# A change to a kernel

A Trainium2 kernel in raw Bass. Each change is traced through the code before it is run; then its result is given, and at the end why.

## The inputs

From the reference program:

~~~python
D_MODEL = 1024
BATCH = 1
SEQ = 512
DEPTH = 2
GRID_W = 64
CTX_LEN = 256
HEAD_DIM = 64
ATT_HEADS = (D_MODEL // 2) // HEAD_DIM
ATT_KV_HEADS = ATT_HEADS // 4
ATT_GROUP = ATT_HEADS // ATT_KV_HEADS
ATT_WIDTH = ATT_HEADS * HEAD_DIM
KV_WIDTH = ATT_KV_HEADS * HEAD_DIM
WINDOW = 128
BLOCK = 128
ROPE_BASE = 10000.0
RWKV_HEADS = (D_MODEL // 2) // HEAD_DIM
RWKV_WIDTH = RWKV_HEADS * HEAD_DIM
DECAY_LORA = 64
ICLR_LORA = 64
GATE_LORA = 128
MLP_HIDDEN = 4 * D_MODEL
N_EVEN = (DEPTH + 1) // 2
N_ODD = DEPTH // 2
NORM_EPS = 1e-6
GN_EPS = 64e-5
ATT_SPLITS = (ATT_WIDTH, KV_WIDTH, KV_WIDTH)
RWKV_SPLITS = (RWKV_WIDTH, RWKV_WIDTH, RWKV_WIDTH, DECAY_LORA, DECAY_LORA, ICLR_LORA, ICLR_LORA, GATE_LORA)
ATT_IN_WIDTH = ATT_WIDTH + 2 * KV_WIDTH
RWKV_IN_WIDTH = 3 * RWKV_WIDTH + 2 * DECAY_LORA + 2 * ICLR_LORA + GATE_LORA
AB_IN_WIDTH = ATT_IN_WIDTH + RWKV_IN_WIDTH
MIX_WIDTH = ATT_WIDTH + RWKV_WIDTH
F32 = jnp.float32
_drawn_inputs = setup_inputs
def setup_inputs(seed: int = 0) -> dict:
    key = jax.random.key(seed)
    ks = jax.random.split(key, 26)
    D = D_MODEL
    def nrm(k, shape, s):
        return jax.random.normal(k, shape, F32) * s
    return {
        'x': nrm(ks[0], (BATCH, SEQ, D), 1.0),
        'c': nrm(ks[1], (BATCH, D), 1.0),
        'ctx': nrm(ks[2], (BATCH, CTX_LEN, D), 1.0),
        'c_ctx': nrm(ks[3], (D,), 1.0),
        'mod_w': nrm(ks[4], (DEPTH, D, 6 * D), 0.5 * D ** -0.5),
        'mod_b': nrm(ks[5], (DEPTH, 6 * D), 0.02),
        'norm_g': 1.0 + nrm(ks[6], (DEPTH, 4, D), 0.02),
        'mlp_w1': nrm(ks[7], (DEPTH, D, MLP_HIDDEN), D ** -0.5),
        'mlp_w2': nrm(ks[8], (DEPTH, MLP_HIDDEN, D), MLP_HIDDEN ** -0.5),
        'ab_w_in': nrm(ks[9], (N_EVEN, D, AB_IN_WIDTH), D ** -0.5),
        'ab_w_out': nrm(ks[10], (N_EVEN, MIX_WIDTH, D), MIX_WIDTH ** -0.5),
        'att_sink': nrm(ks[11], (N_EVEN, ATT_HEADS), 0.5),
        'rwkv_mu': jax.random.uniform(ks[12], (N_EVEN, RWKV_IN_WIDTH), F32, 0.0, 1.0),
        'rwkv_w0': nrm(ks[13], (N_EVEN, 2, RWKV_WIDTH), 0.5),
        'rwkv_w2': nrm(ks[14], (N_EVEN, 2, DECAY_LORA, RWKV_WIDTH), 0.5 * DECAY_LORA ** -0.5),
        'rwkv_a0': nrm(ks[15], (N_EVEN, 2, RWKV_WIDTH), 0.5),
        'rwkv_a2': nrm(ks[16], (N_EVEN, 2, ICLR_LORA, RWKV_WIDTH), 0.5 * ICLR_LORA ** -0.5),
        'rwkv_g2': nrm(ks[17], (N_EVEN, GATE_LORA, RWKV_WIDTH), GATE_LORA ** -0.5),
        'rwkv_kk': 0.85 + nrm(ks[18], (N_EVEN, RWKV_WIDTH), 0.05),
        'rwkv_ka': 1.0 + nrm(ks[19], (N_EVEN, RWKV_WIDTH), 0.05),
        'rwkv_rk': nrm(ks[20], (N_EVEN, RWKV_HEADS, HEAD_DIM), 0.1),
        'rwkv_ln_w': 1.0 + nrm(ks[21], (N_EVEN, RWKV_WIDTH), 0.02),
        'rwkv_ln_b': nrm(ks[22], (N_EVEN, RWKV_WIDTH), 0.02),
        'conv_w_in': nrm(ks[23], (N_ODD, D, 3 * D), D ** -0.5),
        'conv_w': nrm(ks[24], (N_ODD, 3, D), 3.0 ** -0.5),
        'conv_w_out': nrm(ks[25], (N_ODD, D, D), D ** -0.5),
    }
def setup_inputs(seed=0):
    import zlib
    import numpy as np
    out = dict(_drawn_inputs(seed))
    spreads = {}
    factors = {'norm_g': 2.715,
     'att_sink': 64.0,
     'rwkv_w2': 2.894,
     'rwkv_kk': 61.21,
     'rwkv_ka': 2.758,
     'rwkv_ln_w': 38.814,
     'rwkv_ln_b': 34.924}
    for name, (base, spread) in spreads.items():
        noise = np.random.default_rng([zlib.crc32(name.encode()), seed]).standard_normal(out[name].shape)
        drawn = base * np.exp(spread * noise) if base else spread * noise
        out[name] = __import__('jax').numpy.asarray(drawn.astype(out[name].dtype))
    for name, factor in factors.items():
        out[name] = (out[name] * factor).astype(out[name].dtype)
    return out
~~~

## The kernel

This version passes the check below. Parts that the changes do not touch are left out, as marked.

~~~python
_PRM = [("modb0", 48), ("modb1", 48), ("g00", 8), ("g01", 8), ("g02", 8), ("g03", 8), ("g10", 8), ("g11", 8),
        ("g12", 8), ("g13", 8), ("mu", 15), ("w0", 8), ("a0", 8), ("kk", 4), ("ka", 4), ("rk", 4), ("lnw", 4),
        ("lnb", 4), ("cw", 24), ("sink", 8), ("c", 16)]
_CST = [("ident", 128), ("ones", 128), ("onesh", 128), ("scan", 768), ("upper", 64), ("upper_eq", 64), ("lower", 64),
        ("lvl1", 64), ("lvl1t", 64), ("eye64", 64), ("lvl", 5 * 64)]
_CSA = [("rot", 128), ("sel", 512), ("cos", 512), ("sin", 512), ("band_lo", 128), ("band_hi", 128)]
def _columns(table):
    at, out = 0, {}
    for name, n in table:
        out[name] = (at, n)
        at += n
    return out, at
# ... lines 13 to 39 left out
def build(nc, A):
# ... lines 41 to 45 left out
    MUL, ADD, SUB, MAX, MIN = ALU.mult, ALU.add, ALU.subtract, ALU.max, ALU.min
    P = 128
    T = A["x"].shape[2]
    C = A["ctx"].shape[2]
    KT = A["x"].shape[1]
    N = C + T
# ... lines 52 to 54 left out
    HD = 64
    PAIRS = 4
    Q = 64
    G = 2 * N // P
    GD = N // P
    GC = C // P
    NBLK = A["w"].shape[0]
    S_MOD0A, S_IN, S_MOD, S_OUT, S_MLP0, S_CIN, S_COUT, S_MLP1 = 0, 8, 19, 59, 63, 95, 107, 111
# ... lines 63 to 66 left out
    top = ExitStack()
# ... lines 68 to 71 left out
    def sb(stack, name, shape, dt=F32):
        return stack.enter_context(nc.sbuf_tensor(own(name), shape, dt))
    def sems(stack, *names):
        return [stack.enter_context(nc.semaphore(own(n))) for n in names]
# ... lines 76 to 81 left out
            self.eng.wait_ge(self.sem, self.n)
    cst = sb(top, "cst", [P, NCST])
    prm = sb(top, "prm", [P, NPRM])
# ... lines 85 to 91 stand in the diff
    psum = [top.enter_context(nc.psum_tensor(f"bank{i}", [P, 1024], F32)) for i in range(4)]
    def bank(i, lo=0, hi=512):
        return psum[i // 2][:, (i % 2) * 512 + lo:(i % 2) * 512 + hi]
    def K(name, lo=0, hi=None):
        a, n = cst_at[name]
        return cst[:, a + lo:a + (n if hi is None else hi)]
# ... lines 98 to 100 left out
    def R(name, lo=0, hi=None):
        a, n = prm_at[name]
        return prm[:, a + lo:a + (n if hi is None else hi)]
    raw_loaded = sems(top, "raw_loaded0", "raw_loaded1")
    hi_ready = sems(top, "hi_ready0", "hi_ready1")
    split_ready = sems(top, "split_ready0", "split_ready1")
    mod_used = sems(top, "mod_used0", "mod_used1")
    tile_done = [sems(top, f"tile_done{s}0", f"tile_done{s}1") for s in range(2)]
    tile_free = [sems(top, f"tile_free{s}0", f"tile_free{s}1") for s in range(2)]
    def is_mod(n):
        return n < S_IN or S_MOD <= n < S_OUT
    def nth(n):
        return sum(is_mod(m) == is_mod(n) for m in range(n % 2, n + 1, 2))
# ... lines 114 to 116 left out
            def _(pool):
                for s in stack_sems:
                    pool.sem_clear(s)
    def sp_load(sp, n, up=0):
        sp.dma_start(raw[n % 2][:].rearrange("p k m -> p (k m)"), A["w"][n + up]).then_inc(raw_loaded[n % 2], 16)
    def sp_next(sp, n, up=0):
        if is_mod(n):
            sp.wait_ge(mod_used[n % 2], nth(n) + up // 2)
        else:
            sp.wait_ge(split_ready[n % 2], nth(n) + up // 2)
        sp_load(sp, n + 2, up)
    def act_hi(act, n, W, up=0):
        act.wait_ge(raw_loaded[n % 2], 16 * (n // 2 + 1) + 8 * up)
        if nth(n) > 1:
            act.wait_ge(tile_done[n % 2][1], nth(n) - 1 + up // 2)
        nc.scalar.activation(W[0][n % 2][:], raw[n % 2][:], ACT.Copy).then_inc(hi_ready[n % 2], 1)
    def pool_lo(pool, n, W, up=0):
        pool.wait_ge(hi_ready[n % 2], nth(n) + up // 2)
        nc.gpsimd.tensor_tensor(W[1][n % 2][:], raw[n % 2][:], W[0][n % 2][:].bitcast(F32), SUB)\
            .then_inc(split_ready[n % 2], 1)
    def pe_block(pe, n, W, H, up=0, tiles=2, parts=((0, None),), ready=None, start_k=0):
# ... lines 138 to 168 left out
    with ExitStack() as st:
# ... lines 170 to 172 left out
        S = sems(st, "const_in", "x_in", "csig", "cs_ready", "mod_done", "mod_ready", "sq_ready", "sq_used",
# ... lines 174 to 177 left out
        with nc.Block() as block:
            @block.sync
            def _(sp):
                sp.dma_start(prm[:], A["prm"]).then_inc(const_in, 16)
                sp_load(sp, 0)
                sp_load(sp, 1)
                with sp.Fori(0, S_IN // 2) as turn:
                    n = 2 * turn
                    for s in range(2):
                        sp_next(sp, s, n)
                sp.wait_ge(csa_in, 16)
            @block.scalar
            def _(act):
# ... lines 191 to 195 left out
                nc.scalar.activation(cs[:].rearrange("p k c -> p (k c)"), R("c"), ACT.Sigmoid).then_inc(csig, 1)
# ... lines 197 to 204 left out
                nc.scalar.activation(rst[:, 0:C], bank(3, 0, C), ACT.Sqrt, bias=small[:, 0:1], scale=1.0 / D)
                nc.scalar.activation(rst[:, C:N], bank(2), ACT.Sqrt, bias=small[:, 0:1], scale=1.0 / D)\
                    .then_inc(root_ready, 1)
                act.wait_ge(mod_ready, 2)
                for k in range(KT):
# ... lines 210 to 218 stand in the diff
            def _(pe):
                pe.wait_ge(x_in, 48)
                for k in range(KT):
                    pe.wait_ge(sq_ready, k + 1)
                    nc.tensor.matmul(bank(2), K("ones"), sq[k % 2][:, C:N], start=k == 0, stop=k == KT - 1)
                    nc.tensor.matmul(bank(3, 0, C), K("ones"), sq[k % 2][:, 0:C], start=k == 0, stop=k == KT - 1)\
                        .then_inc(sq_used if k < KT - 1 else ssum_done, 1)
                pe.wait_ge(cs_ready, 1)
                for n in range(S_IN):
                    pe.wait_ge(raw_loaded[n % 2], 16 * (n // 2 + 1))
# ... lines 229 to 233 left out
                    last.then_inc(mod_used[n % 2], 1)
            @block.vector
            def _(dve):
# ... lines 237 to 239 left out
                dve.wait_ge(csig, 1)
                link(nc.vector.tensor_tensor(cs[:].rearrange("p k c -> p (k c)"), cs[:].rearrange("p k c -> p (k c)"),
                                             R("c"), MUL))
# ... lines 243 to 252 stand in the diff
                for k in range(KT):
                    if k >= 2:
                        dve.wait_ge(hf_used, k - 1)
# ... lines 256 to 258 left out
            def _(pool):
                for k in range(KT):
                    pool.wait_ge(hhi_ready, k + 1)
                    nc.gpsimd.tensor_tensor(hT[1][:, k], hf[k % 2], hT[0][:, k].bitcast(F32), SUB)\
                        .then_inc(hf_used, 1)
    with ExitStack() as st:
# ... lines 265 to 267 left out
        S = sems(st, "mus_ready", "pad_ready", "pad_used", "base_ready", "mixed", "dve_chain")
        mus_ready, pad_ready, pad_used, base_ready, mixed, dve_chain = S
# ... lines 270 to 276 left out
        with clear_then_block(S) as block:
            @block.sync
            def _(sp):
                sp_next(sp, S_IN)
                with sp.Fori(0, (NB - 1) // 2) as turn:
                    up = 2 * turn
                    for j in range(2):
                        sp_next(sp, S_IN + 1 + j, up)
            @block.tensor
            def _(pe):
                b = lambda s, m: 2 * (2 * s + m)
                bc = lambda s, m: 2 * (2 * s + m) + 1
                both = ((b, (C, N)), (bc, (0, C)))
                for n in range(S_IN, S_IN + 2):
                    pe_block(pe, n, W, hT, parts=both[:1])
                with pe.Fori(0, (NB - 3) // 2) as turn:
                    up = 2 * turn
                    for j in range(2):
                        pe_block(pe, S_IN + 2 + j, W, hT, up=up, parts=both)
                pe_block(pe, S_MOD - 1, W, hT, tiles=1, parts=both[:1])
                pe.sem_inc(tile_done[(S_MOD - 1) % 2][1], 1)
            @block.gpsimd
            def _(pool):
                pool_lo(pool, S_IN, W)
                with pool.Fori(0, (NB - 1) // 2) as turn:
                    up = 2 * turn
                    for j in range(2):
                        pool_lo(pool, S_IN + 1 + j, W, up)
# ... lines 305 to 340 left out
            def _(dve):
# ... lines 342 to 346 left out
                dve.sem_inc(mus_ready, 1)
                for j in range(15):
# ... lines 349 to 355 left out
                    dve.sem_inc(pad_used, 1)
                    dve.wait_ge(tile_free[n % 2][m], nth(n))
                    for lo, hi in segs:
                        o = 2 * (lo > 0)
                        i = nc.vector.scalar_tensor_tensor(d[:, lo - first:hi - first], nb[j % 2][:, o + lo:o + hi],
                                                           mus[:, 1, j:j + 1], d[:, lo - first:hi - first], MUL, ADD)
# ... lines 362 to 380 stand in the diff
                    last = nc.tensor.transpose(psum[3][:, g * P:(g + 1) * P], kvT[:, 1, g * P:(g + 1) * P], K("ident"))
                last.then_inc(vt_done, 1)
                for p in range(PAIRS):
                    pe.wait_ge(ksq_ready, p + 1)
                    if p >= 2:
                        pe.wait_ge(knorm_used, p - 1)
                    for lo, hi in ((0, 512), (512, N)):
# ... lines 388 to 404 stand in the diff
                    act.wait_ge(knorm_sum, p + 1)
                    nc.scalar.activation(nrm[:, p, :], psum[1 + p % 2][:, 0:N], ACT.Sqrt).then_inc(knorm_used, 1)
                act.wait_ge(vt_done, 1)
                nc.scalar.activation(vtok[:].rearrange("p g c -> p (g c)"), psum[3][:, 0:N], ACT.Copy)
            @block.vector
            def _(dve):
                link = Chain(dve, dve_chain)
                for p in range(PAIRS):
                    if p >= 2:
                        dve.wait_ge(knorm_sum, p - 1)
                    nc.vector.tensor_scalar(kkT[:, p, :], kT[:, p, :], R("kk", p, p + 1), None, MUL)
                    link(nc.vector.tensor_scalar(sq[p % 2][:], kT[:, p, :], R("kk", p, p + 1), None, MUL))
                    nc.vector.tensor_tensor(sq[p % 2][:], sq[p % 2][:], sq[p % 2][:], MUL).then_inc(ksq_ready, 1)
                for p in range(PAIRS):
                    dve.wait_ge(knorm_used, p + 1)
# ... lines 420 to 432 stand in the diff
        kd = sb(st, "kd", [P, N])
        vS = sb(st, "vS", [P, GD, HD])
        qs = [sb(st, f"qs{i}", [P, T]) for i in range(2)]
# ... lines 436 to 439 left out
        S = sems(st, "sel_ready", "kd_done", "q_done", "rot_used", "kd_ready", "q_ready", "vs_ready", "s_done",
# ... lines 441 to 447 left out
        with nc.Fori(0, 2) as kv:
            with clear_then_block(S) as block:
                @block.scalar
                def _(act):
# ... lines 452 to 454 left out
                    nc.scalar.activation(vS[:], vtok[:, :, bass.ds(kv * HD, HD)], ACT.Copy).then_inc(vs_ready, 1)
                    act.wait_ge(kd_done, 1)
                    nc.scalar.activation(kd[:, 0:C], psum[0][:, 0:C], ACT.Copy).then_inc(sel_ready, 1)
                    def transposed(u):
# ... lines 459 to 463 left out
                        nc.scalar.activation(pt[u % 2][:, 0:w], psum[2][:, 0:w], ACT.Copy).then_inc(pt_ready, 1)
                    for u, (i, b, h) in enumerate(units):
# ... lines 466 to 469 left out
                        nc.scalar.activation(pr[u % 2][:, 0:w], psum[u % 2][:, 0:w], ACT.Exp,
                                             bias=stat[u % 2][:, 1:2], scale=HD ** -0.5,
                                             accum_out=stat[u % 2][:, 2:3])
                        nc.scalar.activation(stat[u % 2][:, 3:4], stat[u % 2][:, 4:5], ACT.Exp,
                                             bias=stat[u % 2][:, 1:2], scale=1.0).then_inc(exp_ready, 1)
# ... lines 475 to 478 left out
                def _(pe):
# ... lines 480 to 490 left out
                    def scores(u):
# ... lines 492 to 500 left out
                        at = C + js[0] * P
# ... lines 502 to 534 left out
                def _(dve):
# ... lines 536 to 542 left out
                    for i in range(2):
# ... lines 544 to 547 left out
                        dve.sem_inc(q_ready, 1)
# ... lines 549 to 584 left out
                            i = u // (2 * NQ)
                            dve.wait_ge(o_done, u + 1)
                            nc.vector.tensor_copy(attT[:, 2 * kv + i, :], bank(6 + i))
# ... lines 588 to 593 stand in the diff
    vs = sb(drw, "vs", [P, 2, N])
    AR = sb(drw, "AR", [P, G, 2, P])
    bt = sb(drw, "bt", [P, 2, N])
    kt = sb(drw, "kt", [P, 2, N])
# ... lines 598 to 602 left out
    with nc.Fori(0, PAIRS) as p:
        with ExitStack() as st:
# ... lines 605 to 608 left out
            S = sems(st, "lw_in", "lora_done", "sig_ready", "cum_ready", "exc_ready", "exp_ready", "kp_ready",
# ... lines 610 to 612 left out
            with clear_then_block(S) as block:
                @block.sync
                def _(sp):
                    sp.dma_start(lws[:], A["lw"][p]).then_inc(lw_in, 16)
                @block.tensor
                def _(pe):
                    pe.wait_ge(lw_in, 16)
                    for kind in range(2):
                        for d in range(2):
                            r = slice(d * HD, (d + 1) * HD)
                            for lo, hi in ((0, 512), (512, N)):
                                last = nc.tensor.matmul(psum[2 * kind + d][:, lo:hi], lws[r, kind, :],
                                                        lora[r, kind, lo:hi], start=True, stop=True)
                            last.then_inc(lora_done, 1)
                    pe.wait_ge(bsum_in, 1)
                    pe.wait_ge(sig_ready, 4)
                    nc.tensor.matmul(bank(0), K("onesh"), bb[:, 0, 0:T], start=True, stop=True).then_inc(bsum_done, 1)
                @block.scalar
                def _(act):
                    for kind, (dst, bias) in enumerate(((sg, "w0"), (al, "a0"))):
                        for d in range(2):
                            act.wait_ge(lora_done, 2 * kind + d + 1)
                            nc.scalar.activation(dst[:, d, :], psum[2 * kind + d][:, 0:N], ACT.Sigmoid,
                                                 bias=prm[:, bass.ds(prm_at[bias][0] + 4 * d + p, 1)])\
# ... lines 637 to 649 left out
                def _(pool):
                    pool.wait_ge(sig_ready, 4)
                    for d in range(2):
                        i = nc.gpsimd.tensor_tensor(bb[:, d, :], kkT[:, p, :], al[:, d, :], MUL)
                    i.then_inc(bb_ready, 1)
                    pool.wait_ge(cum_ready, 1)
                    nc.gpsimd.tensor_tensor(sg[:], cum[:], sg[:], SUB).then_inc(exc_ready, 1)
                @block.vector
                def _(dve):
# ... lines 659 to 661 left out
                    nc.vector.tensor_tensor_scan(cum[:, 1, :][:, ::-1], K("scan"), sg[:, 1, :][:, ::-1], 0.0, MUL,
                                                 ADD).then_inc(cum_ready, 1)
# ... lines 664 to 689 left out
                    dve.sem_inc(bsum_in, 1)
# ... lines 691 to 698 left out
        with ExitStack() as st:
            att_, btt, ktt, vtt = (sb(st, n, [P, G, P]) for n in ("at_tok", "b_tok", "k_tok", "v_tok"))
            LT, X, XT, W1, MT = (sb(st, n, [P, 2 * G, Q]) for n in ("LT", "X", "XT", "W1", "MT"))
            RBT, RKT = (sb(st, n, [P, 4 * (GD - GC), Q]) for n in ("RBT", "RKT"))
            yS = sb(st, "yS", [P, T])
            Z = sb(st, "Z", [P, 2, ND + 1, Q])
# ... lines 705 to 714 stand in the diff
            def is_lat(g):
                return g % GD >= GC
            def lat(k):
                return k - 2 * GC * (1 + k // (2 * GD))
# ... lines 719 to 726 left out
                return bank((2 * b + 1, 6 + b % 2)[c], 0, 4 * Q)
            def of_chunks(t, b):
                return t[:, 8 * b:8 * b + 8, :].rearrange("p (g c) j -> p g c j", c=2)
# ... lines 730 to 735 stand in the diff
                        if b:
                            pe.wait_ge(l_used, b)
                        for i in range(4):
                            for g in range(4 * b, 4 * b + 4):
                                src = (AR[:, g, 0, :], bt[:, g // GD, (g % GD) * P:(g % GD + 1) * P],
# ... lines 741 to 745 left out
                        for kk_, (src, tile, done, used) in enumerate(((bt, 2, pb_done, pb_used),
# ... lines 747 to 749 left out
                            for g, h, c in units(b):
                                at = 512 * h + (g - 4 * b) * P
# ... lines 752 to 758 left out
                        for g, h, c in units(b):
                            t0, at = (g % GD) * P + c * Q, (g - 4 * b) * Q
# ... lines 761 to 763 left out
                    pe.wait_ge(pb_used, NBT)
                    pe.wait_ge(pk_used, NBT)
                    pe.wait_ge(l_used, NBT)
                    for lv in range(LVL):
                        for b in range(NBT):
                            pe.wait_ge(x_ready, NBT * lv + b + 1)
# ... lines 770 to 774 left out
                        for b in range(NBT):
                            pe.wait_ge(w_ready, NBT * lv + b + 1)
# ... lines 777 to 784 left out
                    def by_chunk(n, b):
                        at = (n // 2 - 4 * b) * Q
                        return chunk_bank(b, n % 2)[:, at:at + Q]
                    for b in range(NBT):
                        pe.wait_ge(x_ready, NBT * LVL + b + 1)
# ... lines 790 to 802 left out
                    for b in range(NBT):
                        pe.wait_ge(me_ready, NBT)
                        if b == 2:
                            pe.wait_ge(fg_ready, 1)
                        for g, h, c in units(b):
                            k = 2 * g + h
                            nc.tensor.matmul(bank(2 * b, (k - 8 * b) * Q, (k - 8 * b + 1) * Q)[half(c)],
                                             XT[half(c), k, :], F[half(c), k, :], start=True, stop=True)
                        for g, h, c in units(b):
                            n = 2 * g + c
                            last = nc.tensor.matmul(by_chunk(n, b)[half(h)],
                                                    ktt[half(c), g, h * Q:(h + 1) * Q],
# ... lines 815 to 820 stand in the diff
                            n = ND * d + s
                            for h in range(2):
                                at = (2 * (s % 2) + d) * Q
# ... lines 824 to 829 stand in the diff
                            g, c = n // 2, n % 2
                            for h in range(2):
                                last = nc.tensor.matmul(bank(s % 2, d * Q, (d + 1) * Q)[half(h)],
# ... lines 833 to 855 stand in the diff
                        act.wait_ge(t_done, b + 1)
                        for i, dst in enumerate((att_, btt, ktt, vtt)):
                            j = nc.scalar.activation(dst[:, 4 * b:4 * b + 4, :],
# ... lines 859 to 868 left out
                def _(pool):
                    for b in range(NBT):
                        k = slice(8 * b, 8 * b + 8)
                        pool.wait_ge(pb_used, b + 1)
                        nc.gpsimd.tensor_tensor(XT[:, k, :], LT[:, k, :],
                                                K("lvl1t").unsqueeze(1).to_broadcast([P, 8, Q]), MUL)\
                            .then_inc(pool_chain, 1)
                        pool.wait_ge(pool_chain, b + 1)
# ... lines 877 to 882 stand in the diff
                    def wide(name, n, lo=0, hi=None):
                        return K(name, lo, hi).unsqueeze(1).to_broadcast([P, n, Q])
                    def wide2(name, n):
                        return K(name).unsqueeze(1).unsqueeze(1).to_broadcast([P, 2, n, Q])
                    nc.vector.memset(Z[:, :, 0, :], 0.0)
                    for b in range(NBT):
# ... lines 889 to 901 left out
                        dve.sem_inc(l_used, 1)
                        dve.wait_ge(xt0_ready, b + 1)
                        nc.vector.tensor_tensor(X[:, 8 * b:8 * b + 8, :], X[:, 8 * b:8 * b + 8, :], wide("eye64", 8),
                                                ADD).then_inc(x_ready, 1)
                    for lv in range(LVL):
                        for b in range(NBT):
                            dve.wait_ge(w_done, NBT * lv + b + 1)
                            nc.vector.tensor_tensor(W1[:, 8 * b:8 * b + 8, :], cols(2 * b, b),
                                                    wide("lvl", 8, lv * Q, (lv + 1) * Q), MUL).then_inc(w_ready, 1)
                        for b in range(NBT):
                            k = slice(8 * b, 8 * b + 8)
                            dve.wait_ge(xx_done, NBT * lv + b + 1)
# ... lines 914 to 927 left out
                    dve.wait_ge(fg_ready, NBT)
                    dve.sem_inc(z_ready, 1)
                    for s in range(ND):
# ... lines 931 to 935 left out
                        dve.wait_ge(u_done, s + 1)
# ... lines 937 to 940 left out
                        nc.vector.tensor_tensor(uf[0], up_.rearrange("p h (d v) -> p d h v", d=2), uf[1], ADD)\
                            .then_inc(u_ready, 1)
                        dve.wait_ge(zp_done, s + 1)
                        for d in range(2):
                            n = ND * d + s
                            i = nc.vector.scalar_tensor_tensor(Z[:, d, s + 1, :], bank(c, d * Q, (d + 1) * Q),
# ... lines 947 to 964 stand in the diff
    h = [sb(out_proj, f"ho{i}", [P, KT, T], F32R) for i in range(2)]
    with ExitStack() as st:
        g2 = sb(st, "g2", [P, PAIRS * P])
        sq = [sb(st, f"gsq{i}", [P, T]) for i in range(2)]
        rg = [sb(st, f"grs{i}", [P, T]) for i in range(2)]
        S = sems(st, "g2_in", "mean_done", "yc_ready", "gsq_ready", "var_done", "root_ready", "yn_ready", "ys_ready",
# ... lines 971 to 973 left out
        with clear_then_block(S) as block:
            @block.sync
            def _(sp):
                sp.dma_start(g2[:], A["g2"]).then_inc(g2_in, 16)
            @block.tensor
            def _(pe):
                for i in range(PAIRS):
                    nc.tensor.matmul(bank(i), K("onesh"), rT[:, i, :], start=True, stop=True).then_inc(mean_done, 1)
                pe.wait_ge(g2_in, 16)
                for i in range(PAIRS):
                    nc.tensor.matmul(bank(4 + i), g2[:, i * P:(i + 1) * P], gT[:], start=True, stop=True)\
                        .then_inc(gate_done, 1)
                for i in range(PAIRS):
                    pe.wait_ge(gsq_ready, i + 1)
                    nc.tensor.matmul(bank(i), K("onesh"), sq[i % 2][:], start=True, stop=True).then_inc(var_done, 1)
            @block.scalar
            def _(act):
# ... lines 991 to 995 left out
                nc.scalar.activation(h[0][:, 0:PAIRS, :], attT, ACT.Copy).then_inc(hi_made, 1)
# ... lines 997 to 1002 left out
                for i in range(PAIRS):
                    act.wait_ge(yn_ready, i + 1)
                    nc.scalar.activation(rT[:, i, :], rT[:, i, :], ACT.Identity, scale=R("lnw", i, i + 1),
                                         bias=R("lnb", i, i + 1)).then_inc(ys_ready, 1)
                for i in range(PAIRS):
                    act.wait_ge(o_ready, i + 1)
                    nc.scalar.activation(h[0][:, PAIRS + i, :], rT[:, i, :], ACT.Copy).then_inc(hi_made, 1)
# ... lines 1010 to 1026 left out
            def _(pool):
                pool.wait_ge(hi_made, 1)
                nc.gpsimd.tensor_tensor(h[1][:, 0:PAIRS, :], attT, h[0][:, 0:PAIRS, :].bitcast(F32), SUB)
                for i in range(PAIRS):
                    pool.wait_ge(hi_made, i + 2)
                    nc.gpsimd.tensor_tensor(h[1][:, PAIRS + i, :], rT[:, i, :], h[0][:, PAIRS + i, :].bitcast(F32),
                                            SUB).then_inc(lo_made, 1)
    one = ((lambda s, m: 2 * s + m, (0, T)),)
    def dense(n0, nb, evac, W, h):
        with nc.Block() as block:
            @block.sync
            def _(sp):
                with sp.Fori(0, nb // 2) as turn:
                    up = 2 * turn
                    for j in range(2):
                        sp_next(sp, n0 + j, up)
            @block.gpsimd
            def _(pool):
                with pool.Fori(0, nb // 2) as turn:
                    up = 2 * turn
                    for j in range(2):
                        pool_lo(pool, n0 + j, W, up)
            @block.tensor
            def _(pe):
                with pe.Fori(0, nb // 2) as turn:
                    up = 2 * turn
                    for j in range(2):
                        pe_block(pe, n0 + j, W, h, up=up, parts=((one[0]),))
            @block.scalar
            def _(act):
                act_hi(act, n0, W)
                act_hi(act, n0 + 1, W)
                for j in range(nb):
                    n = n0 + j
                    for m in range(2):
                        act.wait_ge(tile_done[n % 2][m], nth(n))
                        nc.scalar.activation(evac(2 * j + m), bank(2 * (n % 2) + m), ACT.Copy)\
                            .then_inc(tile_free[n % 2][m], 1)
                    if j + 2 < nb:
                        act_hi(act, n + 2, W)
    def norms(layer, g_post, gate_tile, g_pre=None, pre_layer=None, pre_tile=None):
        with ExitStack() as st:
            sq = [sb(st, f"nsq{i}", [P, T]) for i in range(2)]
            rst = [sb(st, f"nrst{i}", [P, T]) for i in range(2)]
            hf = [sb(st, f"nhf{i}", [P, T]) for i in range(2)]
            S = sems(st, "sq_ready", "sq_used", "root_ready", "x_ready", "hf_ready", "hs_ready", "hhi_ready", "hf_used",
# ... lines 1073 to 1078 stand in the diff
                    for r in range(rounds):
                        for k in range(KT):
                            i = r * KT + k
# ... lines 1082 to 1093 left out
                        act.wait_ge(out_done, 16 * KT)
                        return
                    for k in range(KT):
# ... lines 1097 to 1103 stand in the diff
                def _(pe):
                    for i in range(rounds * KT):
                        pe.wait_ge(sq_ready, i + 1)
                        nc.tensor.matmul(bank(6 + i // KT), K("ones"), sq[i % 2][:], start=i % KT == 0,
                                         stop=i % KT == KT - 1).then_inc(sq_used, 1)
# ... lines 1109 to 1117 stand in the diff
                    for k in range(KT):
                        link(nc.vector.tensor_tensor(yb[:, k, :], yb[:, k, :], rst[0][:], MUL))
                        nc.vector.scalar_tensor_tensor(x[:, k, :], yb[:, k, :], nsc[:, 2, k:k + 1], x[:, k, :], MUL, ADD)\
# ... lines 1121 to 1131 left out
                    def _(pool):
                        for k in range(KT):
                            pool.wait_ge(hhi_ready, k + 1)
                            nc.gpsimd.tensor_tensor(h[1][:, k], hf[k % 2][:], h[0][:, k].bitcast(F32), SUB)\
                                .then_inc(hf_used, 1)
    def mlp(n0, last_phase):
        with ExitStack() as st:
# ... lines 1139 to 1141 left out
            S = sems(st, "sq_ready", "hid_hi", "hid_ready", "dve_chain")
            sq_ready, hid_hi, hid_ready, dve_chain = S
# ... lines 1144 to 1146 left out
                def _(sp):
                    with sp.Fori(0, (NB - 2 * last_phase) // 2) as turn:
                        up = 2 * turn
                        for j in range(2):
                            sp_next(sp, n0 + j, up)
                @block.gpsimd
                def _(pool):
                    with pool.Fori(0, NB // 2) as turn:
                        up = 2 * turn
                        for j in range(2):
                            pool_lo(pool, n0 + j, W, up)
                @block.tensor
                def _(pe):
                    with pe.Fori(0, NB // 8) as turn:
                        up = 8 * turn
                        for j in range(8):
                            pe_block(pe, n0 + j, W, h if j < 4 else hid, up=up, parts=one,
                                     ready=(hid_ready, lambda k: up + k + 1) if j == 4 else None)
# ... lines 1165 to 1216 left out
    with ExitStack() as st:
# ... lines 1218 to 1220 left out
        S = sems(st, "u_ready", "c1_ready", "cv_ready", "chi_ready", "cv_used", "dve_chain")
        u_ready, c1_ready, cv_ready, chi_ready, cv_used, dve_chain = S
# ... lines 1223 to 1239 left out
            def _(act):
                for k in range(KT):
                    act.wait_ge(u_ready, k + 1)
                    if k >= 2:
                        act.wait_ge(cv_used, k - 1)
                    nc.scalar.activation(cv[k % 2][:], u[:, k, 1:T + 1], ACT.Copy,
                                         scale=R("cw", KT + k, KT + k + 1)).then_inc(c1_ready, 1)
                    act.wait_ge(cv_ready, k + 1)
                    nc.scalar.activation(h[0][:, k], cv[k % 2][:], ACT.Copy).then_inc(chi_ready, 1)
            @block.gpsimd
            def _(pool):
                for k in range(KT):
                    pool.wait_ge(chi_ready, k + 1)
                    nc.gpsimd.tensor_tensor(h[1][:, k], cv[k % 2][:], h[0][:, k].bitcast(F32), SUB)\
                        .then_inc(cv_used, 1)
# ... lines 1255 to 1260 left out
def kernel(**inputs):
# ... lines 1262 to 1266 left out
    T, C, D = v["x"].shape[1], v["ctx"].shape[1], v["x"].shape[2]
    KT = D // 128
# ... lines 1269 to 1296 left out
    at, n = _columns(_PRM)
    prm = np.concatenate([parts[name].reshape(128, -1) for name, _ in _PRM], axis=1)
# ... lines 1299 to 1314 left out
~~~

## The check

Each version is built for the chip and then run in the instruction-level simulator with its race detector on. The run must end, and the outputs must be finite and agree with the reference within bounds. A version can fail by a data race, a semaphore race, a deadlock, NaN or inf, wrong values, a read of memory that it has not written, or a refusal by the build. The simulator fills memory that was never written with NaN and refuses most reads of bytes that still belong to an earlier tile.

## Change 1, to the kernel above

~~~diff
--- before.py
+++ after.py
@@ -85,7 +85,8 @@
     x = sb(top, "xres", [P, KT, T])
     yb = sb(top, "yb", [P, KT, T])
     raw = [sb(top, f"raw{s}", [P, KT, 256]) for s in range(2)]
-    mod = sb(top, "mod", [P, 2, 48, 2])
+    mod0 = sb(top, "mod0", [P, 16, 2])
+    mod = sb(top, "mod", [P, 96])
     cs = sb(top, "cs", [P, KT, 2])
     nsc = sb(top, "nsc", [P, 4, KT])
     small = sb(top, "small", [P, 64])
@@ -210,9 +211,9 @@
                     act.wait_ge(hf_ready, k + 1)
                     f = hf[k % 2]
                     nc.scalar.activation(f[:, 0:C], f[:, 0:C], ACT.Identity, scale=nsc[:, 1, k:k + 1],
-                                         bias=mod[:, 0, k, 1:2])
+                                         bias=mod0[:, k, 1:2])
                     nc.scalar.activation(f[:, C:N], f[:, C:N], ACT.Identity, scale=nsc[:, 0, k:k + 1],
-                                         bias=mod[:, 0, k, 0:1]).then_inc(hs_ready, 1)
+                                         bias=mod0[:, k, 0:1]).then_inc(hs_ready, 1)
                     act.wait_ge(hs_ready, k + 1)
                     nc.scalar.activation(hT[0][:, k], f, ACT.Copy).then_inc(hhi_ready, 1)
             @block.tensor
@@ -243,10 +244,10 @@
                 dve.sem_inc(cs_ready, 1)
                 for s in range(2):
                     dve.wait_ge(mod_used[s], S_IN // 2)
-                link(nc.vector.tensor_tensor(mod[:, 0, 0:16, :], bank(0, 0, 32).rearrange("p (m c) -> p m c", c=2),
+                link(nc.vector.tensor_tensor(mod0[:], bank(0, 0, 32).rearrange("p (m c) -> p m c", c=2),
                                              R("modb0", 0, 16).unsqueeze(2).to_broadcast([P, 16, 2]), ADD))
                 for c in range(2):
-                    i = nc.vector.scalar_tensor_tensor(nsc[:, c, :], mod[:, 0, 8:16, c], 1.0, R("g00"), ADD, MUL)
+                    i = nc.vector.scalar_tensor_tensor(nsc[:, c, :], mod0[:, 8:16, c], 1.0, R("g00"), ADD, MUL)
                 i.then_inc(mod_ready, 1)
                 dve.wait_ge(root_ready, 1)
                 link(nc.vector.reciprocal(rst, rst))
@@ -362,19 +363,12 @@
                     i.then_inc(mixed, 1)
     proj.close()
     vtok = sb(att_in, "vtok", [P, GD, P])
-    NM = S_OUT - S_MOD
     with ExitStack() as st:
         sq = [sb(st, f"ksq{i}", [P, N]) for i in range(2)]
         nrm = sb(st, "knorm", [P, PAIRS, N])
-        S = sems(st, "mod_done", "ksq_ready", "knorm_sum", "knorm_used", "knorm_ready", "vt_done", "dve_chain")
-        mod_done, ksq_ready, knorm_sum, knorm_used, knorm_ready, vt_done, dve_chain = S
+        S = sems(st, "ksq_ready", "knorm_sum", "knorm_used", "knorm_ready", "vt_done", "dve_chain")
+        ksq_ready, knorm_sum, knorm_used, knorm_ready, vt_done, dve_chain = S
         with clear_then_block(S) as block:
-            @block.sync
-            def _(sp):
-                with sp.Fori(0, NM // 2) as turn:
-                    up = 2 * turn
-                    for s in range(2):
-                        sp_next(sp, S_MOD + s, up)
             @block.tensor
             def _(pe):
                 for g in range(GD):
@@ -388,17 +382,6 @@
                         last = nc.tensor.matmul(psum[1 + p % 2][:, lo:hi], K("onesh"), sq[p % 2][:, lo:hi],
                                                 start=True, stop=True)
                     last.then_inc(knorm_sum, 1)
-                with pe.Fori(0, NM // 2) as turn:
-                    up = 2 * turn
-                    for s in range(2):
-                        n = S_MOD + s
-                        pe.wait_ge(raw_loaded[n % 2], 16 * (n // 2 + 1) + 8 * up)
-                        for m in range(2):
-                            for k in range(KT):
-                                last = nc.tensor.matmul(psum[0][:, bass.ds(4 * up + 4 * s + 2 * m, 2)],
-                                                        raw[n % 2][:, k, m * P:(m + 1) * P], cs[:, k, :],
-                                                        start=k == 0, stop=k == KT - 1)
-                        last.then_inc(mod_used[n % 2], 1)
             @block.scalar
             def _(act):
                 for p in range(PAIRS):
@@ -420,13 +403,6 @@
                     link(nc.vector.tensor_scalar(nrm[:, p, :], nrm[:, p, :], 1e-12, None, MAX))
                     link(nc.vector.reciprocal(nrm[:, p, :], nrm[:, p, :]))
                     link(nc.vector.tensor_tensor(kkT[:, p, :], kkT[:, p, :], nrm[:, p, :], MUL))
-                for s in range(2):
-                    dve.wait_ge(mod_used[s], S_IN // 2 + NM // 2)
-                nl0 = 32 * 2
-                nc.vector.tensor_tensor(mod[:, 0, 16:48, :], psum[0][:, 0:nl0].rearrange("p (m c) -> p m c", c=2),
-                                        R("modb0", 16, 48).unsqueeze(2).to_broadcast([P, 32, 2]), ADD)
-                nc.vector.tensor_tensor(mod[:, 1, :, :], psum[0][:, nl0:nl0 + 96].rearrange("p (m c) -> p m c", c=2),
-                                        R("modb1").unsqueeze(2).to_broadcast([P, 48, 2]), ADD)
     NQ = T // P
     with ExitStack() as st:
         selS = sb(st, "selS", [P, 2, P])
@@ -588,6 +564,7 @@
     att_in.close()
     NCH = 2 * N // Q
     ND = N // Q
+    TURNS = (S_OUT - S_MOD) // PAIRS // 2
     LVL = 5
     drw = ExitStack()
     lws = sb(drw, "lws", [P, 2, P])
@@ -705,10 +682,12 @@
             F, E, GP, U = LT, X, MT, W1
             S = sems(st, "t_done", "t_ready", "pb_done", "pk_done", "l_done", "pb_used", "pk_used", "l_used",
                      "xt0_ready", "x_ready", "w_done", "w_ready", "xx_done", "me_done", "me_ready", "fg_done", "fg_ready",
-                     "u_done", "u_ready", "zp_done", "z_ready", "y_done", "dve_chain", "pool_chain")
+                     "u_done", "u_ready", "zp_done", "z_ready", "y_done", "dve_chain", "pool_chain", "msum_ready",
+                     "mod_done")
             (t_done, t_ready, pb_done, pk_done, l_done, pb_used, pk_used, l_used, xt0_ready, x_ready, w_done, w_ready,
              xx_done, me_done, me_ready, fg_done, fg_ready, u_done, u_ready, zp_done, z_ready, y_done, dve_chain,
-             pool_chain) = S
+             pool_chain, msum_ready, mod_done) = S
+            msum = [t[:].rearrange("p d n -> p (d n)") for t in (kt, vs)]
             NBT = 3
             def half(i):
                 return slice(i * Q, (i + 1) * Q)
@@ -730,6 +709,13 @@
             def by_head(t, k0, k1):
                 return t[:, k0:k1, :].rearrange("p (g h) j -> p h g j", h=2)
             with clear_then_block(S) as block:
+                @block.sync
+                def _(sp):
+                    with sp.Fori(0, TURNS) as t:
+                        for s in range(2):
+                            n = S_MOD + s
+                            sp.wait_ge(mod_used[n % 2], TURNS * p + t + nth(n))
+                            sp_load(sp, n + 2, 2 * TURNS * p + 2 * t)
                 @block.tensor
                 def _(pe):
                     for b in range(NBT):
@@ -815,6 +801,24 @@
                                                     vtt[half(c), g, h * Q:(h + 1) * Q], start=True, stop=True)
                         last.then_inc(fg_done, 1)
                     pe.wait_ge(fg_ready, NBT)
+                    def state_out(s):
+                        for d in range(2):
+                            n, at = ND * d + s, (s - C // Q) * Q
+                            for h in range(2):
+                                nc.tensor.matmul(bank(2 + d, at, at + Q)[half(h)], Z[half(h), d, s, :],
+                                                 AR[half(h), n // 2, 1, half(n % 2)], start=True, stop=True)
+                    def own_out(s):
+                        for d in range(2):
+                            n = ND * d + s
+                            g, c = n // 2, n % 2
+                            at = (4 * d + (s - C // Q) // 2) * Q
+                            for h in range(2):
+                                o = bank(4 + c, at, at + Q)[half(h)]
+                                nc.tensor.matmul(o, U[half(c), 2 * g + h, :], RBT[half(c), lat(2 * g + h), :],
+                                                 start=True, stop=False)
+                                last = nc.tensor.matmul(o, vtt[half(c), g, h * Q:(h + 1) * Q],
+                                                        RKT[half(c), lat(2 * g + h), :], start=False, stop=True)
+                        return last
                     for s in range(ND):
                         pe.wait_ge(z_ready, s + 1)
                         for d in range(2):
@@ -824,6 +828,8 @@
                                 last = nc.tensor.matmul(bank(6 + h, at, at + Q)[half(n % 2)], E[half(h), n, :],
                                                         Z[half(h), d, s, :], start=True, stop=True)
                         last.then_inc(u_done, 1)
+                        if s >= C // Q:
+                            state_out(s)
                         pe.wait_ge(u_ready, s + 1)
                         for d in range(2):
                             n = ND * d + s
@@ -833,23 +839,19 @@
                                                         btt[half(c), g, h * Q:(h + 1) * Q], U[half(c), 2 * g + h, :],
                                                         start=True, stop=True)
                         last.then_inc(zp_done, 1)
-                    for d in range(2):
-                        for s in range(C // Q, ND):
-                            n, at = ND * d + s, (s - C // Q) * Q
-                            for h in range(2):
-                                nc.tensor.matmul(bank(2 + d, at, at + Q)[half(h)], Z[half(h), d, s, :],
-                                                 AR[half(h), n // 2, 1, half(n % 2)], start=True, stop=True)
-                        for s in range(C // Q, ND):
-                            n = ND * d + s
-                            g, c = n // 2, n % 2
-                            at = (s - C // Q) // 2 * Q
-                            for h in range(2):
-                                o = bank(4 + 2 * d + c, at, at + Q)[half(h)]
-                                nc.tensor.matmul(o, U[half(c), 2 * g + h, :], RBT[half(c), lat(2 * g + h), :],
-                                                 start=True, stop=False)
-                                last = nc.tensor.matmul(o, vtt[half(c), g, h * Q:(h + 1) * Q],
-                                                        RKT[half(c), lat(2 * g + h), :], start=False, stop=True)
-                        last.then_inc(y_done, 1)
+                        if s >= C // Q:
+                            last = own_out(s)
+                    last.then_inc(y_done, 1)
+                    pe.wait_ge(msum_ready, 8 * TURNS)
+                    pe.wait_ge(z_ready, ND + 1)
+                    for t in range(TURNS):
+                        for s in range(2):
+                            for m in range(2):
+                                at = 4 * t + 2 * s + m
+                                last = nc.tensor.matmul(bank(0, at, at + 1),
+                                                        msum[s][:, 256 * t + m * P:256 * t + (m + 1) * P],
+                                                        K("ones", 0, 1), start=True, stop=True)
+                    last.then_inc(mod_done, 1)
                 @block.scalar
                 def _(act):
                     for b in range(NBT):
@@ -877,6 +879,22 @@
                         nc.gpsimd.tensor_tensor(XT[:, k, :], XT[:, k, :],
                                                 K("eye64").unsqueeze(1).to_broadcast([P, 8, Q]), ADD)\
                             .then_inc(xt0_ready, 1)
+                    pool.wait_ge(pk_done, NBT)
+                    with pool.Fori(0, TURNS) as t:
+                        for s in range(2):
+                            n = S_MOD + s
+                            r = raw[n % 2]
+                            pool.wait_ge(raw_loaded[n % 2], 16 * TURNS * p + 16 * t + 16 * (n // 2 + 1))
+                            nc.gpsimd.tensor_tensor(r[:], r[:], cs[:, :, 0].unsqueeze(2).to_broadcast([P, KT, 256]),
+                                                    MUL).then_inc(msum_ready, 1)
+                            for i, w in enumerate((4, 2)):
+                                pool.wait_ge(msum_ready, 8 * t + (4 * s + i + 1))
+                                nc.gpsimd.tensor_tensor(r[:, 0:w, :], r[:, 0:w, :], r[:, w:2 * w, :], ADD)\
+                                    .then_inc(msum_ready, 1)
+                            pool.wait_ge(msum_ready, 8 * t + (4 * s + 3))
+                            nc.gpsimd.tensor_tensor(msum[s][:, bass.ds(256 * t, 256)], r[:, 0, :], r[:, 1, :], ADD)\
+                                .then_inc(msum_ready, 1)
+                            pool.sem_inc(mod_used[n % 2], 1)
                 @block.vector
                 def _(dve):
                     link = Chain(dve, dve_chain)
@@ -947,18 +965,20 @@
                                                                PC[:, n:n + 1], Z[:, d, s + 1, :], MUL, ADD)
                         i.then_inc(z_ready, 1)
                         dve.wait_ge(z_ready, s + 2)
+                    dve.wait_ge(y_done, 1)
+                    own_ = psum[2][:, :].rearrange("p (c d s j) -> p d s c j", c=2, d=2, j=Q)
                     for d in range(2):
-                        dve.wait_ge(y_done, d + 1)
                         y = yS[:] if d == 0 else yS[:][:, ::-1]
                         if d == 0:
                             link(nc.vector.tensor_copy(y, bank(2)))
                         else:
                             link(nc.vector.tensor_tensor(y, bank(3), y, ADD))
-                        own_ = psum[2 + d][:, :].rearrange("p (c w) -> p c w", c=2)[:, :, 0:4 * Q]\
-                            .rearrange("p c (s j) -> p s c j", j=Q)
                         y4 = y.rearrange("p (s c j) -> p s c j", c=2, j=Q)
-                        link(nc.vector.tensor_tensor(y4, own_, y4, ADD))
+                        link(nc.vector.tensor_tensor(y4, own_[:, d], y4, ADD))
                     nc.vector.tensor_copy(rT[:, p, :], yS[:])
+                    dve.wait_ge(mod_done, 1)
+                    nc.vector.tensor_tensor(mod[:, bass.ds(4 * TURNS * p + 16, 4 * TURNS)], bank(0, 0, 4 * TURNS),
+                                            prm[:, bass.ds(4 * TURNS * p + 16, 4 * TURNS)], ADD)
     drw.close()
     out_proj = ExitStack()
     W = [[sb(out_proj, f"wo{i}{s}", [P, KT, 256], F32R) for s in range(2)] for i in range(2)]
@@ -1073,6 +1093,7 @@
                      "dve_chain", "out_done")
             sq_ready, sq_used, root_ready, x_ready, hf_ready, hs_ready, hhi_ready, hf_used, dve_chain, out_done = S
             rounds = 2 if g_pre else 1
+            pre_at = 48 * pre_layer + pre_tile if g_pre else None
             with clear_then_block(S) as block:
                 @block.scalar
                 def _(act):
@@ -1097,7 +1118,7 @@
                         act.wait_ge(hf_ready, k + 1)
                         f = hf[k % 2]
                         nc.scalar.activation(f[:], f[:], ACT.Identity, scale=nsc[:, 3, k:k + 1],
-                                             bias=mod[:, pre_layer, pre_tile + k, 0:1]).then_inc(hs_ready, 1)
+                                             bias=mod[:, pre_at + k:pre_at + k + 1]).then_inc(hs_ready, 1)
                         act.wait_ge(hs_ready, k + 1)
                         nc.scalar.activation(h[0][:, k], f[:], ACT.Copy).then_inc(hhi_ready, 1)
                 @block.tensor
@@ -1109,9 +1130,9 @@
                 @block.vector
                 def _(dve):
                     link = Chain(dve, dve_chain)
-                    nc.vector.tensor_tensor(nsc[:, 2, :], mod[:, layer, gate_tile:gate_tile + KT, 0], R(g_post), MUL)
+                    nc.vector.tensor_tensor(nsc[:, 2, :], mod[:, 48 * layer + gate_tile:48 * layer + gate_tile + KT], R(g_post), MUL)
                     if g_pre:
-                        nc.vector.scalar_tensor_tensor(nsc[:, 3, :], mod[:, pre_layer, pre_tile + KT:pre_tile + 2 * KT, 0],
+                        nc.vector.scalar_tensor_tensor(nsc[:, 3, :], mod[:, pre_at + KT:pre_at + 2 * KT],
                                                        1.0, R(g_pre), ADD, MUL)
                     dve.wait_ge(root_ready, 1)
                     link(nc.vector.reciprocal(rst[0][:], rst[0][:]))
~~~

### Trace

1. Hunks in order.
- `mod` [P,2,48,2] becomes `mod0` [P,16,2] plus `mod` [P,96].
- ACT biases in the first phase read `mod0`.
- DVE writes `mod0` and derives `nsc` from it.
- The key-norm block loses its sync loop, its PE loop over mod tiles (psum[0]), its DVE adds and `mod_done`.
- `TURNS` is added.
- The scan block gains `msum_ready`, `mod_done` and `msum`, which views `kt` and `vs`.
- SP gains a loop that loads `raw`.
- PE gains `state_out` (banks 2, 3) and `own_out` (banks 4, 5) inside the s loop, one `y_done`, then column sums into bank 0.
- Pool gains a loop over `raw`, `cs`, `msum`, `msum_ready` and `mod_used`.
- DVE waits once on `y_done`, reads `psum[2]` through a new view and writes `mod`.
- `norms` reads flat `mod` columns.

2. Sizes. `TURNS` = (59-19)//4//2 = 5. Each p handles 10 tiles, and four p handle 40, tiles 19 to 58. `msum[s]` is 2*768 = 1536 columns and uses 5*256 = 1280. SBUF shrinks: 192 columns become 32+96.

3. Is the SP load sequence aligned? The projection phase issues `sp_next` for 8..18, so tiles up to 20 are already requested. `nth(19)`: mod members of 1,3,..,19 are 1,3,5,7,19, so 5. `nth(20)` is 5 likewise. At p=0, t=0, SP waits `mod_used[1]` >= 5 and loads 21 into raw[1]. `mod_used` holds 4 after phase one, and Pool raises it to 5 after tile 19. At p=0, t=4 the loads are 29 and 30. At p=3, t=4 the wait is 15+4+5 = 24 = 4+20, and the loads are 59 and 60, the first output tiles. The counts agree.

4. Pool's load wait: `16*TURNS*p + 16*t + 16*(n//2+1)`. Tile 19 gives 160, for odd tiles 1..19, ten loads. Tile 20 gives 176, eleven loads. At p=1, t=0, s=0 it is 240, odd tiles 1..29, fifteen loads. Only one load per semaphore is in flight, since each needs a new `mod_used`. Full counts are awaited.

5. Pool's own chain for t=0, s=0. The product increments `msum_ready` to 1. The w=4 add waits 1 and gives 2. The w=2 add waits 2 and gives 3. The last add waits 3 and gives 4. For s=1 the waits are 5, 6, 7 and the end is 8. At t=4 the end is 40, which PE awaits as `8 * TURNS`. Each intermediate dependency is closed by its wait.

6. Then comes `pool.sem_inc(mod_used[n % 2], 1)`. Does anything tie it to completion of the last add? That add reads `r[:, 0, :]` and `r[:, 1, :]` and carries `.then_inc(msum_ready, 1)`. The last wait before the increment is `msum_ready` >= 8t+4s+3, which covers the third operation, not the fourth. No `wait_ge(msum_ready, 8*t + 4*s + 4)` stands between. The increment is its own instruction on the Pool queue. The Trainium skill's PSUM page states that semaphore operations are sequencer instructions, which wait for prior instructions to be dispatched, not finished, and that an increment on a trailing one is no completion signal.

7. Follow it to the consumer. SP: `sp.wait_ge(mod_used[n % 2], TURNS * p + t + nth(n))`, then `sp_load(sp, n + 2, ...)` writes all of `raw[n % 2]`. At p=0, t=0, s=0, Pool may be reading raw[1][:, 0:2, :] when `mod_used[1]` becomes 5, and SP issues the DMA of tile 21 into those bytes. SP has no wait on `msum_ready`. So the read and the DMA write are unordered. The previous PE form was `last.then_inc(mod_used[n % 2], 1)`, attached to the reader itself. Phase one keeps that attached form too. Elsewhere, `dve.sem_inc(cs_ready, 1)` follows a `link(...)`. `Chain` is only partly printed, but its visible end is `self.eng.wait_ge(self.sem, self.n)`, so the bare increment there has a wait in front.

8. Could an earlier instruction close it? The next Pool operation after the increment, at s=1, uses raw[0] and does not precede the signal. The next wait on the fourth increment is 8t+5 in s=1, after `mod_used` has already been raised. Nothing printed closes it.

9. `kt` and `vs` as targets. Pool waits `pk_done` >= NBT = 3. The transposes of both tensors come before pk on PE, whose matmuls complete in program order, and `pk_done` follows the last kt product. The l product's operands (761 to 763) and any DVE use of `vs` are left out. PE later reads `msum` after 40 and DVE ends on `mod_done`, so the next p starts afterwards.

10. PSUM in the s loop. The u step uses 6 and 7, zp uses 0 and 1, `state_out` 2 and 3, `own_out` 4 and 5. `fg_ready` >= NBT precedes the loop, so the earlier contents of 2..5 are evacuated. Within `own_out` each start/accumulate pair is adjacent, so clearing bits over the bank harms no open group. Offsets reach (4+3)*64+64 = 512.

11. Data for the moved matmuls: `state_out(s)` follows `z_ready` >= s+1, and `own_out(s)` follows `u_ready` >= s+1. `y_done` rides on the last matmul at s=11, and PE order covers the state matmuls.

12. DVE view: c stride 512, d stride 256, s stride 64. PE wrote bank 4+c at (4d+(s-4)//2)*64, with c = s%2 because 12d is even. They match `y4`. One PSUM input and one SBUF input are legal.

13. Bank 0 sums: PE waits `z_ready` >= 13, so the DVE reads of banks 0 and 1 are finished. Columns 4t+2s+m number 20, and `mod` receives them at 20p+16. The biases modb0 and modb1 are contiguous at prm 0..95, so columns match. The ones column sums 128 partitions after Pool summed k, which equals the old product for condition 0.

14. `mod` columns 0..15 are never written. Printed readers use 48*layer plus a tile; the `norms` calls are left out, but layer 0 columns 0..15 belong to the first shift and scale, now `mod0`. Pool operands are all SBUF, legal.

15. Weighing: the arithmetic, counts and banks hold. The one fault is the detached `mod_used` increment, first met at p=0, t=0, leaving Pool's last add unordered with the DMA refill of `raw`. A race on `raw` is the forecast; the remaining doubt is whether the builder makes `sem_inc` wait for the engine, which the printed lines do not show.

Verdict before the run: it fails with a data race (chance of passing: 27 in 100).

### Result

The version failed with a data race.

~~~text
RaceCondition: Single-core race (core 0)
WRITE(raw1) without proper synchronization with prior op READ(raw1) which is Pool instruction #37, but this WRITE is only synchronized with Pool instructions through #36. The current op is SDMA packets on HWDGE queue of SP (qSPDynamicHW) engines 0,1,2,3,4,5,6,7,8,9,10,11,12,13,14,15 (#23 on engine 0).
Prior Instruction I-3726 :  PL TensorTensor out=[dt.float32@kt_set:R[Pool_tmp_3731][[1536, 128], [1, 256]]] in=[dt.float32@raw1_set:[[2048, 128], [1, 256]], dt.float32@raw1_set+256:[[2048, 128], [1, 256]]] op=AluOpType.add  update:S[msum_ready]++1
Current Instruction I-2296 :  SP DMACopy out=[dt.float32@raw1_set:[[2048, 128], [1, 2048]], R64[SP_bcreg0_lo:SP_bcreg0_hi]] in=[dt.float32@w_in_set:R[SP_tmp_2294][[2048, 128], [1, 2048]], R64[SP_bcreg0_lo:SP_bcreg0_hi]] queue=qSPDynamicHW mode=Copy oob_is_err=True cce_op=AluOpType.bypass single_packet=False ant_dge_precooked=True  update:S[raw_loaded1]+=16
~~~

## Trying a fix

Steps 6 and 7 found this. Pool #37 is the last add of the `s = 0` tile, reading `raw1` into `kt`; the bare `mod_used[1]` increment vouches only through #36, so SP's `sp_load` write is unordered. A wait for the fourth `msum_ready` increment closes both values of `s`.

~~~diff
--- before.py
+++ after.py
@@ -895,4 +895,5 @@
                             nc.gpsimd.tensor_tensor(msum[s][:, bass.ds(256 * t, 256)], r[:, 0, :], r[:, 1, :], ADD)\
                                 .then_inc(msum_ready, 1)
+                            pool.wait_ge(msum_ready, 8 * t + (4 * s + 4))
                             pool.sem_inc(mod_used[n % 2], 1)
                 @block.vector
~~~

The new wait sees the last add complete before `mod_used` rises, so SP's refill follows the read. Its values, 8t+4 and 8t+8, are exactly the counts reached, ending at 40, so no deadlock arises. No memory is added. The remaining risk is a fault the first one hid: a left-out reader of `kt` or `vs` behind `pk_done`, or the new output banks. The printed counts and columns agree, so a pass is likely. Chance of passing: 86 in 100.

The patched version passed the check.

The run confirms that one wait before the release orders the refill after the last add, and that nothing else fails the check; the patched version was not run on a chip. The patch cures the fault and keeps the whole change. It gives up the overlap of a tile's last add with the next tile's product, since Pool now stops before going on. The forecast's counts, 8t+4, 8t+8 and 40, hold.

## Why change 1 failed

The rule that decides the case is on the Trainium skill's PSUM page: a semaphore operation is sequencer-only and waits for dispatch, not completion, so it signals a finished read only if something else ties it to completion: for example, it rides on the reading instruction, it rides on a drain, or it follows a wait that covers that instruction's increment. Before the change, the release rode on the last matmul that read the buffer.

By that page the early release can happen on a chip too, and the refill could overwrite bytes still being read; whether timing would expose it was not run.

The trace in hindsight. Steps 6 and 7 decided it and hold. Recounted: `TURNS` 5; `nth(19)` 5; SP's last wait 15+4+5 = 24 = 4+20; load waits 160, 176 and 240; `msum_ready` ends at 40; `z_ready` 13; the last `mod` column written is 16+60+19 = 95.

Step 15's doubt is settled: the checker does not order a bare `sem_inc` behind the running add. Steps 9 and 10 lean on left-out lines for the other readers of `kt` and `vs` and for the evacuation of banks 2 to 5; the patched version keeps those reuses and passed. No second fault showed.

To carry over. When a change frees a buffer for a DMA refill, check that the freeing increment is tied to the completion of the last instruction that reads the buffer: for example, it is attached to that instruction or to a drain behind it, or follows a wait that covers that instruction's increment; a wait that stops one operation short leaves the last read open.
